# A change to a kernel

A Trainium2 kernel in raw Bass. Each change is traced through the code before it is run; then its result is given, and at the end why.

## The inputs

From the reference program:

~~~python
D_MODEL = 1024
BATCH = 1
SEQ = 512
DEPTH = 1
ROPE_THETA = 500000.0
EPS = 1e-6
Q_BLOCK = 128
A_HEADS = 8
A_KV_HEADS = 2
A_HEAD_DIM = 64
A_ROT_DIM = A_HEAD_DIM // 4
IDX_HEADS = 8
IDX_DIM = 64
IDX_ROT_DIM = IDX_DIM // 4
INDEX_TOPK_MAX = 256
B_HEADS = 8
B_Q_RANK = 256
B_KV_RANK = 128
B_NOPE_DIM = 64
B_ROPE_DIM = 32
B_V_DIM = 64
D_FF = 2816
CONV_WIDTH = 3
A_Q_W = A_HEADS * A_HEAD_DIM
A_KV_W = A_KV_HEADS * A_HEAD_DIM
IDX_Q_W = IDX_HEADS * IDX_DIM
B_OUT_W = B_HEADS * B_V_DIM
IN_SPLITS = [A_Q_W, A_KV_W, A_KV_W, IDX_Q_W, IDX_DIM, IDX_HEADS,
             B_Q_RANK, B_KV_RANK, B_ROPE_DIM, D_MODEL, D_MODEL]
IN_PROJ_W = int(sum(IN_SPLITS))
IN_OFFSETS = [int(o) for o in np.cumsum(IN_SPLITS)[:-1]]
N_META = 16
GRID_W = 64
HEAD_DIM = 64
BLOCK = 128
A_HEADS_2 = 4
NA_ROWS_MAX = 8
NA_COLS = 16
C_HEADS = 8
C_KV_HEADS = 2
WINDOW = 128
T5_BUCKETS = 32
T5_MAX_DIST = 128
N_BRANCH = 3
BRANCH_W = 512
A_COLS = 3 * A_HEADS_2 * 2 * HEAD_DIM
NEG = -1e30
def setup_inputs(seed=0):
    out = dict(first_inputs(seed))
    for name, value in second_inputs(seed + 1).items():
        if name != "x":
            out[name + "_2"] = value
    return out
def setup_inputs(seed=0):
    import zlib
    import numpy as np
    out = dict(_drawn_inputs(seed))
    spreads = {}
    factors = {'norm_mix_g': 3.638,
     'idx_k_norm_g': 4.987,
     'q_a_norm_g': 8.0,
     'kv_a_norm_g': 8.0,
     'norm_ffn_g': 3.201,
     'conv_b': 5.322,
     'lambda_q2_2': 4.402,
     'lambda_k2_2': 8.0,
     'subln_gain_2': 2.935,
     'sink_logits_2': 8.0,
     'norm_ffn2_2': 3.074}
    for name, (base, spread) in spreads.items():
        noise = np.random.default_rng([zlib.crc32(name.encode()), seed]).standard_normal(out[name].shape)
        drawn = base * np.exp(spread * noise) if base else spread * noise
        out[name] = __import__('jax').numpy.asarray(drawn.astype(out[name].dtype))
    for name, factor in factors.items():
        out[name] = (out[name] * factor).astype(out[name].dtype)
    return out
~~~

## The kernel

This version passes the check below. Parts that the changes do not touch are left out, as marked.

~~~python
from contextlib import ExitStack
import math
import numpy as np
import concourse.bass as bass
from concourse import mybir
P = 128
D = 1024
SEQ = 512
META = 16
T = META + SEQ
KT = D // P
D_FF = 2816
F_TILES = D_FF // P
HALF = F_TILES // 2
# ... lines 15 to 19 left out
LINE = 2 * T - 1
# ... lines 21 to 59 left out
    def turn(period, rot, rows, first=0):
# ... lines 61 to 101 left out
SMALL = {"ik": (0, 1, 64, "idx_k_norm_g"), "cq": (1, 2, P, "q_a_norm_g"), "ckv": (3, 1, P, "kv_a_norm_g")}
SMALL_ORDER = ("ik", "cq", "ckv")
def share_tiles(items, numbers, places, apart=()):
    tiles = [(n, k) for n in numbers for k in range(items[n][3])]
    at, out = 0, []
    for j in range(places):
        end, mine = (j + 1) * len(tiles) // places, []
# ... lines 109 to 119 left out
def work_of_front():
# ... lines 121 to 124 left out
    def dense(n, first=0, end=None):
# ... lines 126 to 165 left out
    ik, cq0, cq1 = add("ik", "I", 0), add("cq", "I", 0), add("cq", "I", 1)
# ... lines 167 to 227 left out
    at = order.index(("rope", items.index(("aq", "A1", 3, KT))))
# ... lines 229 to 254 left out
    return META + (sum(size for _, size in grid_keys(t)) if name == "B2" else P * len(seen_tiles(t)))
# ... lines 256 to 258 left out
def work_of_mixers():
# ... lines 260 to 321 left out
    order.append(("pair", 0))
    dense(n[5], 0, KT // 2)
    order.append(("pair", 1))
    dense(n[5], KT // 2, KT)
    started = False
    for turn, (name, i) in enumerate(TURNS):
# ... lines 328 to 335 left out
        before = BRANCHES[BRANCHES.index(name) - 1] if name != "A2" else None
        for m in {0: (2,), 1: (3, 4), 2: (5,)}.get(turn, (2 * i, 2 * i + 1)):
            if before:
                numbers.append(add("branch", before, m))
# ... lines 340 to 342 left out
        opening = [None, ("vturn", 0), None, ("turn", 0), None, ("pair", 2), None, None]
        sequence = ([] if started else opening) + list(events_of(turn, name))
        started = True
        chunks = iter(share_tiles(items, numbers, sequence.count(None), WIDE))
        for e in sequence:
            if e is None:
# ... lines 349 to 351 left out
    for m in range(KT):
        n = add("branch", "C2", m)
        dense(n, 0, items[n][3])
    return items, order
PAIRS, VALUES = 48, 80
UNITS = 2 * PAIRS
WIDE = ("k", "v", "kv")
# ... lines 359 to 364 left out
ITEMS, ORDER = work_of_mixers()
EARLY = 3
TURNED = {e: x for x, e in enumerate(e for e in ORDER if e[0] in ("turn", "vturn", "oturn"))}
META_TURNED = {e: x for x, e in enumerate(e for e in ORDER if e[0] == "vturn" or
# ... lines 369 to 389 left out
def grid_place(first, size):
    if size == P:
# ... lines 392 to 397 left out
def real_first(u):
    return u < 32 and u % 2 == 0
def places_in(u):
    return (0, SEQ) if real_first(u) else (META, 0)
def inverses(u):
    return u // 2 + 1 if u < 32 else u - 15
def outputs_until(v):
# ... lines 405 to 410 stand in the diff
def events(phase):
    kind = phase[0]
    if kind == "front":
        e = items(len(FRONT_ITEMS[0::2]), len(FRONT_ITEMS[1::2]))
        units, ropes = FRONT_VALUES, len(ROPES)
        e.update(s_full=48, scored=units, negm=units, probs=units, rinv=units, o_full=48, o_out=48,
                 o_hi=16, normal=32, pt_full=len(FRONT_TURNED), pt_a=len(FRONT_TURNED), o_low=4, turned=len(SWAPPED), roped=ropes, rope_step=len(SWAPPED),
                 cos_done=ropes, y_done=KT - 1, added=KT - 1, last_added=1, topped=4, x_hi=KT, x_lo=KT, small_sq=4, small_sum=3, small_root=3,
                 small_rstd=3, small_diag=3, small_bcast=3, small_tmp=3, small_hi=3, small_lo=3, key_ready=1, iw_full=1, iw_ready=1, dots_full=16,
                 relu_ready=32, isc_added=32, causal_in=1)
        return 1, e
    if kind == "mixers":
# ... lines 423 to 429 stand in the diff
                 y_done=branches - 1, added=15, last_added=1, bias_ok=32, meta_zero=1)
        e.update(norm_events(KT, True))
        e.update({f"bias_in{r}": bias_landed(max(b for b in range(80) if b % RING == r)) for r in range(RING)})
        return 1, e
    if kind == "resplit":
        return 1, {"xhi_ready": KT, "xn_ready": KT}
    if kind in ("proj_out", "down"):
        e = {**items(1, 1), **({"sq_ready": 2, "sq_added": 2} if sums_squares(phase) else {})}
        if phase in UNSCALED:
            e.update({"xhi_ready": 2, "xn_ready": 2})
        if phase == ("down", 1, 1):
            e.update({"gain_sq_ready": 2, "gain_sq_added": 2})
        if phase == ("down", 3, 1):
            e.update({"plain_ready": 2})
        return 4, e
    if kind == "up":
        e = {**items(1, 1), "hid_hi": 1, "hid_ready": 1, "silu_ready": 1, "hid_ready_f32": 1}
        if phase[1] == 1:
            e.update({"conv_last": 2, "conv_mid": 2, "conv_done": 2})
# ... lines 449 to 465 left out
        self.before, self.turn = {}, 0
# ... lines 467 to 473 left out
    def at(self, event, k):
        return self.turn * self.each.get(event, 0) + (self.before.get(event, 0) + k)
# ... lines 476 to 493 left out
def build(nc, A, out):
    with ExitStack() as ctx:
# ... lines 496 to 500 left out
        xn_hi = sb("xn_hi", [P, KT, T], F32R)
# ... lines 502 to 506 left out
        w_hi = [sb(f"w_hi{s}", [P, HALF, P], F32R) for s in range(2)]
        w_lo = [sb(f"w_lo{s}", [P, HALF, P], F32R) for s in range(2)]
# ... lines 509 to 512 left out
        probs = sb("probs", [P, 2, T])
# ... lines 514 to 581 left out
        mx, negm, rowsum, rinv = small[:, 0:2], small[:, 2:4], small[:, 4:6], small[:, 6:8]
# ... lines 583 to 590 left out
        acc = ctx.enter_context(nc.psum_tensor("acc", [P, 4, 512], F32))
# ... lines 592 to 601 left out
        S = {name: ctx.enter_context(nc.semaphore(name)) for name in EVENTS}
# ... lines 603 to 634 left out
        branch = {"A1": by_rows(A["w_branch_a"]), "B1": by_rows(A["w_branch_b"])}
# ... lines 636 to 643 left out
        def banks(ps, first, blk, rows=slice(0, P)):
# ... lines 645 to 695 left out
        def _(sp):
            n = Tally(sp)
            def load(slot, k, parts):
                sp.wait_ge(fills, 6)
                sp.wait_ge(S[f"split{slot}"], n.at(f"split{slot}", 2 * k - 2))
# ... lines 701 to 747 left out
            def bias_load(b):
# ... lines 749 to 751 left out
                sp.wait_ge(S["scored"], n.at("scored", 2 * pair_of_load(b - RING) + 2 if b >= RING else 0))
# ... lines 753 to 764 left out
            def grid_load(i, hh):
                slot = grid_slot(i, hh)
                if i < 2:
                    sp.wait_ge(S["scored"], n.at("scored", 2 * (12 + slot) + 2))
# ... lines 769 to 775 left out
            for index, ph in enumerate(PHASES):
# ... lines 777 to 782 left out
                elif kind == "front":
# ... lines 784 to 794 left out
                    sp.dma_start(pos_i, spread(A["positions"], SEQ)).then_inc(pos_in, 16)
# ... lines 796 to 859 left out
        def _(pool):
# ... lines 861 to 869 left out
            for index, ph in enumerate(PHASES):
# ... lines 871 to 898 left out
                if ph == ("front",):
                    for what, j, *part in FRONT_ORDER:
                        if what == "rope":
                            x, _, cos, _, rows = rope_of(j)
                            pool.wait_ge(rotary_in, 2)
                            if j == front_item("ik", 0):
                                pool.wait_ge(S["key_ready"], n.at("key_ready", 1))
                            made = roped_item(j)
                            pool.wait_ge(S[f"acc_free{made % 2}"], n.at(f"acc_free{made % 2}", k_of_item(made)))
                            pool.wait_ge(S["roped"], n.at("roped", ROPES[j]))
                            pool.tensor_tensor(rope_x[0:rows, :], x, cos[0:rows, :], ALU.mult).then_inc(S["cos_done"], 1)
                        elif what == "dense" and FRONT_ITEMS[j][0:2] == ("branch", "A1") and FRONT_ITEMS[j][2] < KT - 1:
# ... lines 911 to 918 left out
                if ph == ("mixers",):
                    pool.wait_ge(S["rstd_ready"], n.at("rstd_ready", 1))
                    pool.wait_ge(S["xn_ready"], n.at("xn_ready", KT))
                    for j, x in ((2, qbuf[:, 0, META:T]), (0, gate_of[0]), (1, gate_of[1])):
                        pool.wait_ge(S[f"acc_free{j % 2}"], n.at(f"acc_free{j % 2}", k_of_item(j)))
                        pool.tensor_tensor(x, x, rstd[:, META:T], ALU.mult).then_inc(S["early_scaled"], 1)
                    pool.wait_ge(S["early_scaled"], n.at("early_scaled", EARLY))
# ... lines 926 to 931 left out
                    for what, j, *part in ORDER:
                        if what == "pair" and 16 <= j + 2 < 32:
                            for u in (2 * j + 4, 2 * j + 5):
                                b, (_, i, t, hh) = load_of_unit(u), place_of_unit(u)
                                slot = grid_slot(i, hh)
                                pool.wait_ge(S["scored"], n.at("scored", 2 * pair_of_load(b - RING) + 2))
# ... lines 938 to 940 left out
                                dst = bias_ring[b % RING][:, META:columns_seen("B2", t)]
# ... lines 942 to 945 left out
                        elif (what == "dense" and ITEMS[j][0] == "branch" and part[1] == 4 and ITEMS[j][1] != "A2"
                              and ITEMS[j][1:3] != ("C2", KT - 1)):
                            sums += 1
                            pool.wait_ge(S["y_done"], n.at("y_done", KT + sums))
                            total = merged[:, ITEMS[j][2], META:T]
                            pool.tensor_tensor(total, total, gate_of[ITEMS[j][2]], ALU.add).then_inc(S["added"], 1)
        @block.tensor
        def _(pe):
            n = Tally(pe)
            def item(slot, k, tiles, m, xh, xl, blk, x_ready=None, place=lambda t: t):
                pe.wait_ge(S[f"split{slot}"], n.at(f"split{slot}", 2 * k - 1))
                pe.wait_ge(S[f"acc_free{slot}"], n.at(f"acc_free{slot}", k - 1))
                for t in range(tiles):
                    if t == first_part(tiles):
                        pe.wait_ge(S[f"split{slot}"], n.at(f"split{slot}", 2 * k))
                    if x_ready:
                        pe.wait_ge(S[x_ready], n.at(x_ready, t + 1 - tiles))
                    for w, x in ((w_hi, xh), (w_hi, xl), (w_lo, xh)):
                        for b, (c, size) in enumerate(segs(blk)):
                            mm = pe.matmul(acc[0:m, 2 * slot + b, 0:size], w[slot][:, t, 0:m], x[:, place(t), c:c + size],
                                           start=(t == 0 and w is w_hi and x is xh),
                                           stop=(t == tiles - 1 and w is w_lo))
                mm.then_inc(S[f"item_done{slot}"], 1)
            def bridge(count, bank=sco[:, 0, 0:P]):
                for _ in range(count):
# ... lines 971 to 978 left out
                        S["sq_used"], 1)
                else:
                    pe.wait_ge(S["sq_added"], n.at("sq_added", 0))
                    pe.matmul(sco[:, 2, :], ones[:, :], square_sum[:, META:T], start=True, stop=True).then_inc(
                        S["sq_used"], 1)
            def front():
                def dense(j, first, end):
# ... lines 986 to 992 stand in the diff
                        if kind == "branch":
                            if name == "B1":
                                pe.wait_ge(S["o_low"], n.at("o_low", 4))
                            else:
# ... lines 997 to 1013 stand in the diff
                    pe.wait_ge(S[f"acc_free{j % 2}"], n.at(f"acc_free{j % 2}", k_of_item(j)))
                def rope(j):
                    if j not in SWAPPED:
                        return
                    x, matrix, _, _, rows = rope_of(j)
                    if j == front_item("ik", 0):
# ... lines 1020 to 1023 left out
                def score(u):
# ... lines 1025 to 1031 left out
                    else:
                        pe.wait_ge(S["scored"], n.at("scored", u - 1))
                    pe.matmul(sco[:, u % 2, :], qbuf[0:96, head % 2, TILES[t][0]:TILES[t][0] + P],
                              kbuf[0:96, head % 2, META:T], start=True, stop=True).then_inc(S["s_full"], 1)
                def pair(p):
# ... lines 1037 to 1040 left out
                    pe.wait_ge(S["scored"], n.at("scored", 32 + 2 * p))
# ... lines 1042 to 1045 left out
                    mm.then_inc(S["s_full"], 1)
# ... lines 1047 to 1055 left out
                def turn_probs(v):
                    x = FRONT_TURNED["turn", v]
                    if v < 32:
                        pe.wait_ge(S["probs"], n.at("probs", v + 1))
# ... lines 1060 to 1109 left out
                def small_sum(name):
                    first, count, rows, _ = SMALL[name]
# ... lines 1112 to 1118 left out
                    pe.wait_ge(S["small_sq"], n.at("small_sq", first + count))
                    for j in range(4):
                        for k in range(count):
                            mm = pe.matmul(sco[:, 3, j:j + 1], small_square[k][0:rows, P * j:P * j + P], ones[0:rows, 0:1],
                                           start=k == 0, stop=k == count - 1)
# ... lines 1124 to 1142 left out
                def turn_index_weights(j):
                    taken(front_item("ik", 0))
# ... lines 1145 to 1147 left out
                def make_lines():
                    pe.wait_ge(load_in, 16 * TABLE_LOADS)
                    pe.wait_ge(vec_copied, 1)
                    for b in range(3):
                        size = min(352, LINE - 352 * b)
                        mm = pe.matmul(line_banks[b][:, 0:size], table, onehot[:, 352 * b:352 * b + size], start=True,
                                       stop=True)
                    mm.then_inc(lines_full, 1)
                def dots(x):
                    i, j = divmod(x, 4)
                    if x == 0:
                        pe.wait_ge(S["roped"], n.at("roped", score_of_rope("ik")))
# ... lines 1160 to 1165 left out
                    for hh, bank in enumerate(dots_banks(x)):
# ... lines 1167 to 1169 left out
                for what, j, *part in FRONT_ORDER:
                    if what == "dense":
                        dense(j, *part)
# ... lines 1173 to 1190 left out
                    elif what == "pair":
                        pair(j)
# ... lines 1193 to 1197 left out
                        values_of_pair(j)
                    elif what == "vturn":
                        turn_values(j)
                    elif what == "oturn":
                        turn_outputs(j)
            def mixers():
                def dense(j, first, end):
# ... lines 1205 to 1216 stand in the diff
                            else:
# ... lines 1218 to 1238 stand in the diff
                    pe.wait_ge(S["sq_added"], n.at("sq_added", 0))
                    for b, (c, size) in enumerate(segs(2)):
                        mm = pe.matmul(sco[:, 2 + b, 0:size], ones[:, :], square_sum[:, c:c + size], start=True, stop=True)
                    mm.then_inc(S["sq_used"], 1)
                counts = dict(pairs=0, meta=0)
                def scores(pair):
                    name, i, t, _ = place_of_unit(2 * pair)
# ... lines 1246 to 1248 left out
                    if pair == 0:
                        pe.wait_ge(S["root_ready"], n.at("root_ready", 1))
                        pe.wait_ge(S["early_scaled"], n.at("early_scaled", 1))
                    if t == 1:
                        for kind in ("kv" if name == "C2" else "k", "q"):
                            j = ITEMS.index((kind, name, i // 2 * 2 if kind == "kv" else i, KT))
                            pe.wait_ge(S[f"acc_free{j % 2}"], n.at(f"acc_free{j % 2}", k_of_item(j)))
                    pe.wait_ge(S["scored"], n.at("scored", 2 * pair))
                    if name == "C2":
                        seen = seen_tiles(t)
                        size = P * len(seen)
                        parts = ([(0, 0, META + size)] if seen[0] == 1 else
                                 [(META, TILES[seen[0]][0], size), (0, 0, META)])
                        parts = [(hh, 2 * hh, to, c, keys) for to, c, keys in parts for hh in range(2)]
                    elif name == "B2":
                        c, size = META + grid_keys(t)[0][0], columns_seen(name, t)
                        parts = [(0, 0, size)] if t == 1 else [(META, c, size - META), (0, 0, META)]
                        parts = [(hh, 2 * hh, to, c, keys) for to, c, keys in parts for hh in range(2)]
                    else:
                        parts = [(0, 1, 0, 0, META), (0, 0, 0, META, SEQ), (1, 2, 0, META, SEQ), (1, 1, SEQ - META, 0, META)]
                    for x, (hh, bank, to, c, size) in enumerate(parts):
                        r = slice(64 * hh, 64 * hh + 64)
                        if name == "A2" and x == 3:
                            pe.wait_ge(S["meta_scored"], n.at("meta_scored", pair + 1))
                        mm = pe.matmul(sco[:, bank, to:to + size], qbuf[r, i % 2, TILES[t][0]:TILES[t][0] + P],
                                       kbuf[r, keys_at(name, i), c:c + size], start=True, stop=True)
                        if name == "A2" and x == 0:
                            mm.then_inc(S["meta_scored"], 1)
                    mm.then_inc(S["s_full"], 1)
# ... lines 1278 to 1283 left out
                def turn_meta(sources):
                    pe.wait_ge(S["scored"], n.at("scored", 2 * min(counts["pairs"], 16)))
                    pe.wait_ge(S["meta_out"], n.at("meta_out", counts["meta"]))
                    counts["meta"] += 1
                    for k, (src, side) in enumerate(sources):
                        mm = pe.transpose(meta_turned[:, k * P:k * P + side], src, eye[0:side, 0:side])
                    mm.then_inc(S["meta_full"], 1)
                def turn_probs(v):
                    u = unit_of_value(v)
                    name, i, t, hh = place_of_unit(u)
                    if name == "A2":
                        pe.wait_ge(S["mixed"], n.at("mixed", v + 1))
# ... lines 1296 to 1304 left out
                    blocks = {"A2": [(P * b, P) for b in range(4)], "B2": GRID_TURNS[t]}.get(
                        name, [(P * b, P) for b in range(len(seen_tiles(t)))])
                    for b, (at, size) in enumerate(blocks):
                        mm = pe.transpose(turned_of[x % 2][0:size, b * P:(b + 1) * P],
                                          prob_of[u % 4][:, real + at:real + at + size], eye)
                    mm.then_inc(S["pt_full"], 1)
                def values(v, heads=1):
# ... lines 1312 to 1320 left out
                    tiles = {"A2": [(k, every) for k in range(1, 5)], "B2": [grid_place(*keys) for keys in grid_keys(t)],
# ... lines 1322 to 1334 left out
                def turn_values(turn):
# ... lines 1336 to 1338 left out
                    pe.wait_ge(S[f"acc_free{j % 2}"], n.at(f"acc_free{j % 2}", k_of_item(j)))
# ... lines 1340 to 1378 left out
            def final():
# ... lines 1380 to 1387 left out
                sums(probs[:, 1, :], False).then_inc(S["sq_used"], 1)
                pe.wait_ge(S["plain_ready"], n.at("plain_ready", 0))
                turn_out(right_banks, 4)
            for index, ph in enumerate(PHASES):
# ... lines 1392 to 1419 left out
                elif kind in ("proj_out", "up", "down"):
                    blk = columns_of(ph)
                    tiles, xh, xl = (KT, xn_hi, xn_lo) if kind == "up" else (item_tiles(ph)[0], hid_hi, hid_lo)
# ... lines 1423 to 1443 left out
        def _(act):
            n = Tally(act)
            def split_hi(slot, k, tiles):
                act.wait_ge(S[f"raw_in{slot}"], n.at(f"raw_in{slot}", 32 * k))
                act.wait_ge(S[f"item_done{slot}"], n.at(f"item_done{slot}", k - 1))
                for a, b, parts in split_parts(tiles):
                    act.activation(w_hi[slot][:, a:b, :], raw[slot][:, a:b, :], ACT.Copy).then_inc(
# ... lines 1451 to 1454 left out
            def front(following):
                def take_item(j):
# ... lines 1457 to 1459 left out
                    if kind != "branch":
                        act.wait_ge(S[f"item_done{slot}"], n.at(f"item_done{slot}", k))
# ... lines 1462 to 1480 left out
                    elif kind == "gate":
                        if name == "A1":
                            act.wait_ge(S["scored"], n.at("scored", 32))
# ... lines 1484 to 1492 left out
                def exps(u):
                    act.wait_ge(S["negm"], n.at("negm", u + 1))
                    if u >= 8:
                        act.wait_ge(S["rinv"], n.at("rinv", u - 7))
                    act.activation(front_probs[u % 4], front_probs[u % 4], ACT.Exp, bias=negm4[:, u % 4:u % 4 + 1],
                                   accum_out=rowsum8[:, u % 8:u % 8 + 1]).then_inc(S["probs"], 1)
# ... lines 1499 to 1529 left out
                def first_split(j, part):
                    act.wait_ge(S[f"raw_in{j}"], n.at(f"raw_in{j}", 32))
                    a, b, _ = split_parts(KT)[part]
                    act.activation(w_hi[j][:, a:b, :], raw[j][:, a:b, :], ACT.Copy).then_inc(S[f"hi_ready{j}"], 1)
# ... lines 1534 to 1538 left out
                def square_small(name):
                    first, count, rows, _ = SMALL[name]
                    for k in range(count):
                        item = FRONT_ITEMS.index((name, "I", k, KT))
                        act.wait_ge(S[f"acc_free{item % 2}"], n.at(f"acc_free{item % 2}", k_of_item(item)))
# ... lines 1544 to 1547 left out
                def root_small(name):
                    _, count, rows, _ = SMALL[name]
# ... lines 1550 to 1552 left out
                    act.activation(x_root, sco[:, 3, 0:4], ACT.Sqrt, scale=1.0 / (count * rows), bias=eps).then_inc(
# ... lines 1554 to 1559 left out
                def take_small(name):
                    hi, first, count = (cq_hi, 0, 2) if name == "cq" else (ckv_hi, 2, 1)
                    for k in range(count):
# ... lines 1563 to 1576 left out
                def take_dots(x):
                    act.wait_ge(S["dots_full"], n.at("dots_full", x + 1))
                    for hh, bank in enumerate(dots_banks(x)):
# ... lines 1580 to 1584 left out
                for what, j, *part in FRONT_ORDER:
                    if what == "dense" and part[1] == FRONT_ITEMS[j][3]:
                        if later is not None:
# ... lines 1588 to 1593 left out
                    elif what == "first":
                        first_split(j, *part)
# ... lines 1596 to 1619 left out
                    elif what == "pair":
# ... lines 1621 to 1633 left out
                        take_outputs(j)
                    if what in ("turn", "vturn", "oturn", "value", "both") and later is not None:
                        split_item(later)
                        later = None
                split_item(later)
            def mixers(following):
                def take_item(j):
# ... lines 1641 to 1647 stand in the diff
                        first = 1 - slot
# ... lines 1649 to 1654 stand in the diff
                    elif kind == "q":
                        dst, src = qbuf[:, at % 2, META:T], acc[:, slot, :]
                        if name == "B2":
                            dst = dst.rearrange("p (j y c) -> p j y c", j=4, y=NA_ROWS)
                            src = src.rearrange("p (y j c) -> p j y c", j=4, y=NA_ROWS)
                        act.activation(dst, src, ACT.Copy).then_inc(free, 1)
# ... lines 1661 to 1669 stand in the diff
                            act.activation(vT[0:64, c], acc[64:P, b, 0:T // 2], ACT.Copy).then_inc(freed, 1)
                    elif kind == "gate" and j < EARLY:
                        act.activation(gate_of[at], acc[:, slot, :], ACT.Copy).then_inc(free, 1)
                    elif kind == "gate":
                        if name == "B2":
                            act.wait_ge(S["y_done"], n.at("y_done", at + 1))
                        elif name == "C2":
                            act.wait_ge(S["added"], n.at("added", at + 1))
                        act.activation(gate_of[at], acc[:, slot, :], ACT.Tanh, scale=0.5).then_inc(free, 1)
                def split_item(j):
                    tiles = ITEMS[j + 2][3] if j + 2 < len(ITEMS) else following[j % 2]
                    split_hi(j % 2, k_of_item(j) + 1, tiles)
                def exps(u):
                    name, i, t, hh = place_of_unit(u)
                    b, cols = u % 4, slice(0, columns_seen(name, t))
                    act.wait_ge(S["negm"], n.at("negm", u + 1))
                    r = u % 8
                    if u >= 8:
                        ev, k = ("lam_step", (u - 8) // 2 + 1) if u < 40 else ("rinv", inverses(u - 8))
                        act.wait_ge(S[ev], n.at(ev, k))
                    act.activation(prob_of[b][:, cols], prob_of[b][:, cols], ACT.Exp, bias=negm4[:, b:b + 1],
                                   accum_out=rowsum8[:, r:r + 1]).then_inc(S["probs"], 1)
# ... lines 1692 to 1695 left out
                def take_probs(v):
                    name, i, t, hh = place_of_unit(unit_of_value(v))
                    x, seen = TURNED["turn", v], 2 if name == "B2" else columns_seen(name, t) // P
# ... lines 1699 to 1704 left out
                def take_values(turn):
# ... lines 1706 to 1708 left out
                    if turn == 0:
                        act.wait_ge(S["early_scaled"], n.at("early_scaled", EARLY))
# ... lines 1711 to 1746 left out
                def early_gates():
                    act.wait_ge(S["early_scaled"], n.at("early_scaled", EARLY))
# ... lines 1749 to 1794 left out
            for index, ph in enumerate(PHASES):
# ... lines 1796 to 1820 left out
                elif kind == "final":
# ... lines 1822 to 1824 left out
                    for j in range(4):
                        act.wait_ge(out_turned, j + 1)
                        act.activation(x_out[:, j, 0:SEQ], left_banks[j], ACT.Identity, scale=x_rstd[:, j:j + 1]).then_inc(
# ... lines 1828 to 1836 left out
                elif kind in ("proj_out", "down"):
                    blk = columns_of(ph)
                    def turn(i, tiles=own):
                        for s in range(2):
                            if tiles[s]:
                                split_hi(s, 2, tiles[s])
                            if sums_squares(ph):
                                c0 = META if blk == 1 else 0
                                act.wait_ge(S[f"acc_free{s}"], n.at(f"acc_free{s}", 1))
# ... lines 1846 to 1871 left out
                elif kind == "up":
# ... lines 1873 to 1889 left out
                    def turn(i, tiles=own, first=False):
# ... lines 1891 to 1893 left out
                        if ph[1] == 1:
                            for s in range(2):
# ... lines 1896 to 1898 left out
                                act.wait_ge(S[f"acc_free{s}"], n.at(f"acc_free{s}", 1))
# ... lines 1900 to 1916 left out
        def _(dve):
# ... lines 1918 to 1958 left out
            def split_lo(slot, k, tiles):
                done = 2 * k - 2
                for a, b, parts in split_parts(tiles):
                    done += parts
                    dve.wait_ge(S[f"hi_ready{slot}"], n.at(f"hi_ready{slot}", done))
                    dve.tensor_tensor(w_lo[slot][:, a:b, :], raw[slot][:, a:b, :],
                                      w_hi[slot][:, a:b, :].bitcast(F32), ALU.subtract).then_inc(S[f"split{slot}"], parts)
# ... lines 1966 to 1968 left out
            def front(following):
                def take_item(j):
                    kind, name, at, tiles = FRONT_ITEMS[j]
                    slot, k = j % 2, k_of_item(j)
                    if kind == "branch":
                        gate = (gates_b if name == "B1" else gates_a)[at]
                        g = FRONT_ITEMS.index(("gate", name, at, KT))
                        dve.wait_ge(S[f"acc_free{g % 2}"], n.at(f"acc_free{g % 2}", k_of_item(g)))
                        dve.wait_ge(S[f"item_done{slot}"], n.at(f"item_done{slot}", k))
                        dve.scalar_tensor_tensor(out=gate, in0=gate, scalar=1.0, in1=acc[:, slot, :], op0=ALU.add,
                                                 op1=ALU.mult).then_inc(S[f"acc_free{slot}"], 1)
                        if name == "A1" and at == KT - 1:
                            b = FRONT_ITEMS.index(("branch", "B1", at, 4))
                            dve.wait_ge(S[f"acc_free{b % 2}"], n.at(f"acc_free{b % 2}", k_of_item(b)))
                            dve.wait_ge(S[f"acc_free{slot}"], n.at(f"acc_free{slot}", k))
                            last_sum(gate)
                        elif name == "A1":
                            dve.wait_ge(S[f"acc_free{slot}"], n.at(f"acc_free{slot}", k))
# ... lines 1987 to 2004 left out
                def score(u):
                    b, (at, t, hh) = u % 4, front_unit(u)
                    dve.wait_ge(S["s_full"], n.at("s_full", u + 1 if u < 32 else u // 2 + 17))
# ... lines 2008 to 2010 left out
                    dve.tensor_tensor_reduce(out=front_probs[b], in0=sco[:, u % 2, :],
                                             in1=(causal if u < 32 else isc)[t - 1],
                                             scale=96 ** -0.5 if u < 32 else 0.125, scalar=-3e38, op0=ALU.add,
                                             op1=ALU.max, accum_out=mx4[:, b:b + 1]).then_inc(S["scored"], 1)
                    dve.wait_ge(S["scored"], n.at("scored", u + 1))
                    dve.tensor_scalar(negm4[:, b:b + 1], mx4[:, b:b + 1], -1.0, None, ALU.mult).then_inc(S["negm"], 1)
                def invert(v):
                    dve.wait_ge(S["probs"], n.at("probs", v + 1))
# ... lines 2019 to 2032 left out
                def first_split(j, part):
                    dve.wait_ge(S[f"hi_ready{j}"], n.at(f"hi_ready{j}", part + 1))
                    a, b, _ = split_parts(KT)[part]
                    dve.tensor_tensor(w_lo[j][:, a:b, :], raw[j][:, a:b, :], w_hi[j][:, a:b, :].bitcast(F32),
                                      ALU.subtract).then_inc(S[f"split{j}"], 1)
# ... lines 2038 to 2046 left out
                def scale_small(name):
                    _, count, rows, gain = SMALL[name]
# ... lines 2049 to 2053 left out
                    for k in range(count):
# ... lines 2055 to 2058 left out
                        ins.then_inc(S["key_ready" if name == "ik" else "small_tmp"], 1)
                def lower_small(name):
                    hi, lo, first, count = (cq_hi, cq_lo, 0, 2) if name == "cq" else (ckv_hi, ckv_lo, 2, 1)
# ... lines 2062 to 2076 left out
                def take_lines():
                    dve.wait_ge(lines_full, 1)
                    for b in range(3):
                        size = min(352, LINE - 352 * b)
# ... lines 2081 to 2183 left out
            def mixers(following):
                sums = [0]
                def take_item(j):
                    kind, name, at, tiles = ITEMS[j]
                    slot, k = j % 2, k_of_item(j)
                    if kind == "branch":
# ... lines 2190 to 2194 left out
                        dve.wait_ge(S[f"acc_free{g % 2}"], n.at(f"acc_free{g % 2}", k_of_item(g)))
                        dve.wait_ge(S[f"item_done{slot}"], n.at(f"item_done{slot}", k))
                        dve.scalar_tensor_tensor(out=dst, in0=gate_of[at], scalar=1.0, in1=acc[:, slot, :], op0=ALU.add,
                                                 op1=ALU.mult).then_inc(S[f"acc_free{slot}"], 1)
                        dve.wait_ge(S[f"acc_free{slot}"], n.at(f"acc_free{slot}", k))
# ... lines 2200 to 2207 left out
                def score(u):
# ... lines 2209 to 2215 left out
                    dve.wait_ge(S["s_full"], n.at("s_full", u // 2 + 1))
# ... lines 2217 to 2227 left out
                    dve.tensor_tensor_reduce(out=out, in0=added, in1=biases, scale=0.125, scalar=least, op0=ALU.add,
                                             op1=ALU.max, accum_out=mx4[:, b:b + 1]).then_inc(S["scored"], 1)
                    dve.wait_ge(S["scored"], n.at("scored", u + 1))
                    dve.tensor_scalar(negm4[:, b:b + 1], mx4[:, b:b + 1], -1.0, None, ALU.mult).then_inc(S["negm"], 1)
                def mix_maps(pair):
                    b, r = 2 * pair % 4, 2 * pair % 8
                    first, second = prob_of[b], prob_of[b + 1]
                    dve.wait_ge(S["probs"], n.at("probs", 2 * pair + 2))
                    dve.reciprocal(rinv8[:, r:r + 2], rowsum8[:, r:r + 2]).then_inc(S["rinv"], 1)
                    dve.wait_ge(S["rinv"], n.at("rinv", pair + 1))
                    dve.scalar_tensor_tensor(out=rinv8[:, r + 1:r + 2], in0=rowsum8[:, r:r + 1], scalar=neg_lam,
                                             in1=rinv8[:, r + 1:r + 2], op0=ALU.mult, op1=ALU.mult).then_inc(S["lam_step"], 1)
                    dve.wait_ge(S["lam_step"], n.at("lam_step", pair + 1))
# ... lines 2241 to 2244 left out
                    last.then_inc(S["mixed"], 1)
# ... lines 2246 to 2263 left out
                def normalize(u):
                    name, i, t, hh = place_of_unit(u)
                    r, x = u % 8, prob_of[u % 4][:, 0:columns_seen(name, t)]
                    dve.wait_ge(S["probs"], n.at("probs", u + 1))
# ... lines 2268 to 2376 left out
            for index, ph in enumerate(PHASES):
# ... lines 2378 to 2411 left out
                elif kind in ("proj_out", "down"):
                    blk = columns_of(ph)
                    factor = 0.5 if ph != ("down", 1, ph[2] if kind == "down" else 0) else 1.0
                    def turn(i, tiles=own):
                        for s in range(2):
                            dve.wait_ge(S[f"item_done{s}"], n.at(f"item_done{s}", 1))
                            x = span(one(h[:, bass.ds(i * 2 + s, 1), :]), blk)
                            dve.scalar_tensor_tensor(out=x, in0=banks(acc, 2 * s, blk), scalar=factor, in1=x,
                                                     op0=ALU.mult, op1=ALU.add).then_inc(S[f"acc_free{s}"], 1)
# ... lines 2421 to 2443 left out
                elif kind == "up":
# ... lines 2445 to 2458 left out
                    def scale(s):
                        dve.wait_ge(S[f"item_done{s}"], n.at(f"item_done{s}", 1))
# ... lines 2461 to 2525 left out
    arrays.update(c_square=square, c_onehot=onehot, c_band=band)
    nope, first, second = np.split(arrays["w_uq"], [64, 80], axis=-1)
# ... lines 2528 to 2534 left out
~~~

## The check

Each version is built for the chip and then run in the instruction-level simulator with its race detector on. The run must end, and the outputs must be finite and agree with the reference within bounds. A version can fail by a data race, a semaphore race, a deadlock, NaN or inf, wrong values, a read of memory that it has not written, or a refusal by the build. The simulator fills memory that was never written with NaN and refuses most reads of bytes that still belong to an earlier tile.

## Change 1, to the kernel above

~~~diff
--- before.py
+++ after.py
@@ -405,6 +405,19 @@
     return v + 1 if v < 16 else 16 + (v - 16) // 2 + 1
 def first_part(tiles):
     return tiles // 2 if tiles >= 4 else tiles
+def products(first, end, tiles, slot, wide):
+    lead, tail = min(end, 2), max(first, tiles - 2 if wide else tiles)
+    out = []
+    if first < lead:
+        for b in (slot, 1 - slot) if wide else (slot,):
+            for parts in ((0, 1), (2,)):
+                out += [(t, b, part) for t in range(first, lead) for part in parts]
+    for t in range(max(first, lead), max(tail, lead)):
+        if t < end:
+            out += [(t, b, part) for part in range(3) for b in ((0, 1) if wide else (slot,))]
+    for b in (1 - slot, slot) if wide else ():
+        out += [(t, b, part) for t in range(max(tail, lead), end) for part in range(3)]
+    return out
 def split_parts(tiles):
     half = first_part(tiles)
     return [(0, half, 1), (half, tiles, 1)] if half < tiles else [(0, tiles, 2)]
@@ -423,7 +436,7 @@
         e = items(len(ITEMS[0::2]), len(ITEMS[1::2]))
         count = {name: sum(x[0] == name for x in ORDER) for name in ("pair", "turn", "value", "vturn", "oturn")}
         gates, branches = (sum(x[0] == kind for x in ITEMS) for kind in ("gate", "branch"))
-        e.update(s_full=count["pair"], meta_scored=16, half_free=sum(x[0] in WIDE for x in ITEMS), scored=UNITS, negm=UNITS, probs=UNITS, lam_step=16, mixed=16,
+        e.update(s_full=count["pair"], meta_scored=16, half_free=sum(x[0] in WIDE for x in ITEMS), half_done=sum(x[0] in WIDE for x in ITEMS), scored=UNITS, negm=UNITS, probs=UNITS, lam_step=16, mixed=16,
                  pt_full=len(TURNED), pt_a=len(TURNED), meta_full=len(META_TURNED),
                  meta_out=len(META_TURNED), o_low=4, o_full=48, rinv=16 + 64, o_out=48, o_hi=32, normal=64,
                  early_used=KT - 1, early_scaled=EARLY, early_gate=2, sink_exp=32, sink_sum=32, squares_in=4, o_root=4, o_rstd=4, o_scaled=4, gate_ready=gates,
@@ -986,7 +999,7 @@
                     kind, name, at, tiles = FRONT_ITEMS[j]
                     slot, k = j % 2, k_of_item(j)
                     if first == 0:
-                        pe.wait_ge(S[f"split{slot}"], n.at(f"split{slot}", 2 * k - 1))
+                        pe.wait_ge(S[f"hi_ready{slot}"], n.at(f"hi_ready{slot}", 2 * k - 1 if first_part(tiles) < tiles else 2 * k))
                         pe.wait_ge(S[f"acc_free{slot}"], n.at(f"acc_free{slot}", k - 1))
                         if kind == "bq" and at == 0 or kind == "bkv" and at == 0:
                             pe.wait_ge(S["small_lo"], n.at("small_lo", 2 if kind == "bq" else 3))
@@ -997,17 +1010,18 @@
                                 pe.wait_ge(S["o_out"], n.at("o_out", 48))
                     xh, xl = {"bq": (cq_hi, cq_lo), "bkv": (ckv_hi, ckv_lo)}.get(
                         kind, outputs[name] if kind == "branch" else (xn_hi, xn_lo))
-                    for t in range(first, end):
-                        if kind == "ik":
+                    for t, b, part in products(first, end, tiles, slot, False):
+                        w, x = ((w_hi, xh), (w_hi, xl), (w_lo, xh))[part]
+                        if kind == "ik" and part == 0:
                             if t == 0:
                                 pe.wait_ge(x_copied_act, 2)
                             pe.wait_ge(S["x_lo"], n.at("x_lo", t + 1))
-                        if t == first_part(tiles):
+                        if t == 0 and part == 2:
+                            pe.wait_ge(S[f"split{slot}"], n.at(f"split{slot}", 2 * k - 1 if first_part(tiles) < tiles else 2 * k))
+                        if t == first_part(tiles) and part == 0:
                             pe.wait_ge(S[f"split{slot}"], n.at(f"split{slot}", 2 * k))
-                        for w, x in ((w_hi, xh), (w_hi, xl), (w_lo, xh)):
-                            mm = pe.matmul(acc[:, slot, 0:SEQ], w[slot][:, t, :], x[:, t, META:T],
-                                           start=(t == 0 and w is w_hi and x is xh),
-                                           stop=(t == tiles - 1 and w is w_lo))
+                        mm = pe.matmul(acc[:, b, 0:SEQ], w[slot][:, t, :], x[:, t, META:T],
+                                       start=(t == 0 and part == 0), stop=(t == tiles - 1 and part == 2))
                     if end == tiles:
                         mm.then_inc(S[f"item_done{slot}"], 1)
                 def taken(j):
@@ -1205,12 +1219,10 @@
                     kind, name, at, tiles = ITEMS[j]
                     slot, k, wide = j % 2, k_of_item(j), kind in WIDE
                     if first == 0:
-                        pe.wait_ge(S[f"split{slot}"], n.at(f"split{slot}", 2 * k - 1))
+                        pe.wait_ge(S[f"hi_ready{slot}"], n.at(f"hi_ready{slot}", 2 * k - 1))
                         pe.wait_ge(S[f"acc_free{slot}"], n.at(f"acc_free{slot}", k - 1))
-                        if j > 0 and ITEMS[j - 1][0] in WIDE and not wide:
+                        if j > 0 and ITEMS[j - 1][0] in WIDE:
                             pe.wait_ge(S["half_free"], n.at("half_free", sum(x[0] in WIDE for x in ITEMS[:j])))
-                        elif wide and j > 0:
-                            pe.wait_ge(S[f"acc_free{1 - slot}"], n.at(f"acc_free{1 - slot}", (j + 1) // 2))
                         if kind == "branch":
                             if name == "A2":
                                 pe.wait_ge(S["o_low"], n.at("o_low", 4))
@@ -1218,21 +1230,26 @@
                                 pe.wait_ge(S["o_out"], n.at("o_out", 32 if name == "B2" else 48))
                     xh, xl = outputs[name] if kind == "branch" else (xn_hi, xn_lo)
                     parts = [(0, META + SEQ // 2), (META + SEQ // 2, SEQ // 2)] if wide and name == "B2" else segs(2 if wide else 1)
-                    for t in range(first, end):
-                        if t == first_part(tiles):
+                    for t, b, part in products(first, end, tiles, slot, wide):
+                        w, x = ((w_hi, xh), (w_hi, xl), (w_lo, xh))[part]
+                        c, size = parts[b if wide else 0]
+                        to = META if wide and name == "B2" and b == 1 else 0
+                        if t == 0 and part == 0 and b != slot:
+                            pe.wait_ge(S[f"acc_free{1 - slot}"], n.at(f"acc_free{1 - slot}", (j + 1) // 2))
+                        if t == 0 and part == 2 and b == slot:
+                            pe.wait_ge(S[f"split{slot}"], n.at(f"split{slot}", 2 * k - 1))
+                        if t == first_part(tiles) and part == 0:
                             pe.wait_ge(S[f"split{slot}"], n.at(f"split{slot}", 2 * k))
-                        if j == 0:
+                        if j == 0 and part == 0:
                             pe.wait_ge(S["xn_ready"], n.at("xn_ready", t + 1 - KT))
-                        elif j == EARLY:
+                        elif j == EARLY and part == 0:
                             pe.wait_ge(S["xn_ready"], n.at("xn_ready", t + 1))
-                        for w, x in ((w_hi, xh), (w_hi, xl), (w_lo, xh)):
-                            for b, (c, size) in enumerate(parts):
-                                to = META if wide and name == "B2" and b == 1 else 0
-                                mm = pe.matmul(acc[:, b if wide else slot, to:to + size], w[slot][:, t, :], x[:, t, c:c + size],
-                                               start=(t == 0 and w is w_hi and x is xh),
-                                               stop=(t == tiles - 1 and w is w_lo))
-                        if j == EARLY - 1 and t < tiles - 1:
+                        mm = pe.matmul(acc[:, b, to:to + size], w[slot][:, t, :], x[:, t, c:c + size],
+                                       start=(t == 0 and part == 0), stop=(t == tiles - 1 and part == 2))
+                        if j == EARLY - 1 and t < tiles - 1 and part == 2:
                             mm.then_inc(S["early_used"], 1)
+                        if wide and t == tiles - 1 and part == 2 and b != slot:
+                            mm.then_inc(S["half_done"], 1)
                     if end == tiles:
                         mm.then_inc(S[f"item_done{slot}"], 1)
                 def sum_squares():
@@ -1641,7 +1658,9 @@
                     kind, name, at, tiles = ITEMS[j]
                     slot, k = j % 2, k_of_item(j)
                     free = S[f"acc_free{slot}"]
-                    if kind != "branch":
+                    if kind in WIDE:
+                        act.wait_ge(S["half_done"], n.at("half_done", sum(x[0] in WIDE for x in ITEMS[:j + 1])))
+                    elif kind != "branch":
                         act.wait_ge(S[f"item_done{slot}"], n.at(f"item_done{slot}", k))
                     if kind in ("k", "v") and name == "B2":
                         dst = kbuf[:, at % 2, :] if kind == "k" else vT[:, :]
@@ -1649,6 +1668,7 @@
                         if first == 0:
                             act.activation(dst[:, 0:META], acc[:, 0, 0:META], ACT.Copy)
                         act.activation(by_columns(dst, first), grid_bank(first), ACT.Copy).then_inc(S["half_free"], 1)
+                        act.wait_ge(S[f"item_done{slot}"], n.at(f"item_done{slot}", k))
                         if first == 1:
                             act.activation(dst[:, 0:META], acc[:, 0, 0:META], ACT.Copy)
                         act.activation(by_columns(dst, 1 - first), grid_bank(1 - first), ACT.Copy).then_inc(free, 1)
@@ -1661,9 +1681,13 @@
                     elif kind in ("k", "v"):
                         dst = kbuf[:, at % 2, :] if kind == "k" else vT[:, :]
                         for b, freed in ((1 - slot, S["half_free"]), (slot, free)):
+                            if b == slot:
+                                act.wait_ge(S[f"item_done{slot}"], n.at(f"item_done{slot}", k))
                             act.activation(dst[:, T // 2 * b:T // 2 * (b + 1)], acc[:, b, 0:T // 2], ACT.Copy).then_inc(freed, 1)
                     elif kind == "kv":
                         for b, freed in ((1 - slot, S["half_free"]), (slot, free)):
+                            if b == slot:
+                                act.wait_ge(S[f"item_done{slot}"], n.at(f"item_done{slot}", k))
                             c = slice(T // 2 * b, T // 2 * (b + 1))
                             for half in range(2):
                                 act.activation(kbuf[64 * half:64 * half + 64, at // 2, c], acc[0:64, b, 0:T // 2], ACT.Copy)
~~~

### Trace

1. The hunks in diff order.
- `products(first, end, tiles, slot, wide)` is new. It lists (tile, bank, part) triples, with part 0 = w_hi·xh, 1 = w_hi·xl, 2 = w_lo·xh.
- `events("mixers")` gains `half_done`, counted as the number of WIDE items.
- Front `dense`: the opening wait moves from `split` to `hi_ready`, a `split` wait appears at t = 0 part 2, and the loop runs over `products`. It touches acc bank `slot`.
- Mixers `dense` opening: `hi_ready` replaces `split`. `half_free` is awaited after any wide item, and the `acc_free{1-slot}` wait leaves this place.
- Mixers `dense` loop: `products` order, the `acc_free{1-slot}` wait at the other bank's first product, and a `half_done` increment.
- ACT `take_item`: wide items wait `half_done` first and `item_done` before bank `slot` (B2 k/v, other k/v, kv).

2. Does `products` give every triple once, for any chunk?
- Narrow, (0, 8), tiles 8: lead = 2, tail = 8. Output is t0p0, t0p1, t1p0, t1p1, t0p2, t1p2, then t2..t7 with parts 0, 1, 2. That is 24 triples.
- Narrow (4, 8): lead = 2, first < lead is false, and the middle covers 4..7.
- Tiles 2: the lead alone gives 6 triples ending t1p2. Tiles 1: t0p0, t0p1, t0p2.
- Wide (0, 8), slot 1: lead t0, t1 on bank 1 then bank 0. Middle t2..t5 alternates banks. Tail t6, t7 runs on bank 0, then on bank 1.
- Wide (0, 1) then (1, 3): lead is 1, then 2, so t0, then t1 and t2, each once.
- Wide (7, 8): tail = max(7, 6) = 7, the middle is empty, and t7 runs on both banks. Wide (2, 4): tail = 6, the `t < end` filter keeps 2 and 3, and range(6, 4) is empty.

No chunk drops or repeats a product.

3. Are `start` and `stop` on the first and last product of each bank? Over a whole item, each bank's first triple is t0p0 and its last is t(tiles-1)p2. Two groups are open at once in a wide item, but in banks 0 and 1. The Trainium skill's PSUM page says a first matmul clears bits over its own 2 KiB bank only, so bank 0's start at t0 leaves bank 1's partial sums alone. Sizes stay within 512 fp32, and B2's bank 1 writes columns 16 to 271.

4. Is w_hi ready under the new front wait? DVE's `split_lo` awaits `hi_ready` at 2k-2 plus `parts`, with `split_parts` giving 1 + 1 when `first_part(tiles) < tiles` and a single 2 otherwise.
- Tiles 8, k = 1: value 1 covers w_hi tiles 0..3, and the lead reads 0 and 1.
- Tiles 4: first part is 2, so the lead still fits in the first half.
- Tiles 2 or 1: the wait is 2k, the whole item.

`first_split` also increments `hi_ready{j}` by one per part. The increment argument of `split_hi` is cut in the print, but DVE's printed wait needs exactly this count. Reading w_hi while DVE reads it too is no conflict.

5. Is w_lo written before its first read? Part 2 of t0 is its first use, and there `split` is awaited at 2k-1 (2k for one-part items). For t ≥ first_part, `t == first_part(tiles) and part == 0` awaits 2k, which also implies the second half of w_hi because DVE awaited it. In a wide item that wait sits at t4, in the middle section, on both banks, before t6 and t7. In mixers the t0 wait carries `b == slot`, and bank `slot` comes first in the lead, so the other bank's part 2 follows it. Mixers uses 2k-1 unconditionally; its printed items have KT tiles or branch tiles running to 4, both of two parts. Closed.

6. Does the lost early `split` wait uncover an x operand? `ik` keeps `x_copied_act` and `x_lo` at part 0, and part 1 of the same tile follows it. Item 0 of mixers keeps its `xn_ready` wait per tile. Item EARLY = 3 awaits `xn_ready` t+1 at each part 0, so t6 is guarded in either bank. `bq`, `bkv` and branches keep their own waits at `first == 0`.

7. `early_used`: item 2 increments it at part 2 with t < 7. The order is t0p2, t1p2, t2p2 … t6p2, seven increments = KT-1. At each, all three reads of that tile are issued earlier on TensorE. The tensor-engine page says matmuls complete in program order, so reuse of xn tile t after count t+1 is sound.

8. Bank reuse across items.
- Wide j = 3, slot 1: bank 1 was item 1's, covered by `acc_free1` at k-1 = 1. Bank 0 was item 2's, awaited as `acc_free0` at (3+1)//2 = 2 before bank 0's first product.
- Wide j = 6 after wide 5, slot 0: bank 0 is 5's other bank, released by `half_free`, now awaited at start for wide items too. Its own `acc_free0` count is 3. Bank 1 is 5's own bank, awaited as `acc_free1` at 7//2 = 3 (items 1, 3 and 5).
- Narrow after wide: `half_free` is awaited as before.

If the item opens with chunk (0, 1), t0 still includes both banks, so the wait is not skipped.

9. Can ACT read a bank still being accumulated? `half_done` sits on t7, part 2, `b != slot`, the last product into bank 1-slot. ACT then reads 1-slot while TensorE writes bank `slot`: different banks, hence no collision. `item_done` stands before every read of bank `slot`. For B2 with slot 0, first = 1: `grid_bank(1)`, then the wait, then `acc[:, 0, 0:META]`. With slot 1, first = 0: the META columns and `grid_bank(0)` are both bank 0, done under `half_done`. `grid_bank` itself is left out; its index is taken as the bank, as its use beside META suggests.

10. Does ACT's earlier write to kbuf or vT overtake older reads? The readers of the keys and values there are TensorE scores and transposes. `half_done` comes from a matmul that completes after all earlier TensorE matmuls. Only bank `slot`'s tail lies between it and `item_done`, always in the same `dense` call, and it reads w and xn only.

11. Counts and cycles. `half_done` rises once per wide item; ACT awaits the number of wide items up to and including j, and the total matches `events`. The increment lands on a different matmul from `item_done`. `S` is made from `EVENTS`, whose definition is left out; `half_done` enters through `events`. Every moved TensorE wait names an item before j, or j's own split, which depends on the same slot's previous `item_done`, and ACT's `half_done` and `item_done` waits name j's own products on TensorE, so no cycle forms.

12. Weighing. No fault follows from the printed lines. The summation order changes only fp32 rounding. The riskiest new access is ACT's read of bank 1-slot before the item ends; `if wide and t == tiles - 1 and part == 2 and b != slot` closes it. What remains is unseen: `EVENTS`, `grid_bank` and the chunks of `share_tiles`. The forecast is that the version passes.

Verdict before the run: it passes the check (chance of passing: 88 in 100).

### Result

The version passed the check.

## Why change 1 passed

A near version failed with a data race:

~~~text
RaceCondition: Single-core race (core 0)
READ(xn_hi) without proper synchronization with prior op WRITE(xn_hi) which is Activation instruction #918, but this READ is only synchronized with Activation instructions through #917.
Prior Instruction I-12439 : ACT Activation wait:S[early_used]>=5 out=[dt.float32r@xn_hi_set+2112:[[4224, 128], [1, 528]]] in=[dt.float32@pt_set:[[1280, 128], [1, 528]], 0, 1, 0] func=ActivationFunctionType.Copy  update:S[xhi_ready]++1
[cut]
~~~

From that version to this one:

~~~diff
--- before.py
+++ after.py
@@ -1243,5 +1243,5 @@
                         if j == 0 and part == 0:
                             pe.wait_ge(S["xn_ready"], n.at("xn_ready", t + 1 - KT))
-                        elif j == EARLY and part == 0 and b == slot:
+                        elif j == EARLY and part == 0:
                             pe.wait_ge(S["xn_ready"], n.at("xn_ready", t + 1))
                         mm = pe.matmul(acc[:, b, to:to + size], w[slot][:, t, :], x[:, t, c:c + size],
~~~

The easiest place to break is item EARLY in mixers, which reads `xn_hi` tiles while ACT is still writing them (`update:S[xhi_ready]++1`). The rule, from the code, is that the `xn_ready` wait must precede the first product of each tile in issue order, whichever bank that product fills, unless another wait already orders that read after ACT's write.

EARLY is 3, so `slot` is 1. `products` starts with bank 1 at t0 and t1. The middle section then runs `for b in ((0, 1) if wide else (slot,))`, so bank 0 reads t2 to t5 first, and the tail also gives bank 0 first for t6 and t7. `elif j == EARLY and part == 0:` waits on each bank's part 0, so these reads are covered.

The near version added `and b == slot`. At t2 to t7 bank 0's part 0 then came before the wait. Its message fits: the write has row step 4224 = 8·528 and offset 2112 = 4·528 if counted in elements, which is tile 4, matching `early_used` >= 5. The read is likely the triple (4, 0, 0) on TensorE; the message does not name it. Why t2 and t3 were not reported first is not shown.

In the starting kernel the wait stood before both banks' products of each tile. Nothing here was run on a chip.

The trace in hindsight. The forecast was right. Step 6 decided it: "Item EARLY = 3 awaits `xn_ready` t+1 at each part 0, so t6 is guarded in either bank", although it named t6 only, and bank 0 already leads at t2. Step 12 ranked the ACT read behind `half_done` as riskiest; the near run failed at the `xn_ready` wait instead.

Step 8 took item 3 as wide with `ITEMS` left out; the near failure supports that, since for a narrow item `b == slot` always holds. Step 9 guessed `grid_bank`, step 5 the item sizes and step 11 `EVENTS`; the pass raises no objection to any of them in the simulator.

To carry over. When a loop over tiles and banks is reordered, list which bank reads each tile first in every section, and check that the wait for that tile precedes that read rather than a fixed bank's.
